# A change to a kernel

A Trainium2 kernel in raw Bass. Each change is traced through the code before it is run; then its result is given, and at the end why.

## The inputs

From the reference program:

~~~python
D_MODEL = 1024
BATCH = 1
SEQ = 512
DEPTH = 2
N_A = DEPTH // 2
N_B = DEPTH - N_A
POOL_WINDOWS = (2, 4, 8, 16)
N_GROUPS = len(POOL_WINDOWS)
GROUP_DIM = D_MODEL // N_GROUPS
N_HEADS = 8
HEAD_DIM = D_MODEL // (2 * N_HEADS)
V_DIM = 2 * HEAD_DIM
QK_WIDTH = N_HEADS * 2 * HEAD_DIM
V_WIDTH = N_HEADS * V_DIM
D_FF = 4 * D_MODEL
N_BUCKETS = 32
MAX_DISTANCE = 128
Q_BLOCK = 128
EPS = 1e-6
kernel_name = "yoco_pool_diffattn_hybrid"
_drawn_inputs = setup_inputs
def setup_inputs(seed: int = 0) -> dict:
    key = jax.random.key(seed)
    ks = jax.random.split(key, 24)
    f = jnp.float32
    nrm = lambda k, shape, sc: jax.random.normal(k, shape, f) * sc
    return {
        "x": nrm(ks[0], (BATCH, SEQ, D_MODEL), 1.0),
        "norm_mix": 1.0 + nrm(ks[1], (DEPTH, D_MODEL), 0.05),
        "norm_mlp": 1.0 + nrm(ks[2], (DEPTH, D_MODEL), 0.05),
        "pool_w": nrm(ks[3], (N_A, N_GROUPS, GROUP_DIM, GROUP_DIM), GROUP_DIM ** -0.5),
        "pool_scale": 1.0 + nrm(ks[4], (N_A, D_MODEL), 0.05),
        "kv_norm": 1.0 + nrm(ks[5], (D_MODEL,), 0.05),
        "w_kv": nrm(ks[6], (D_MODEL, QK_WIDTH + V_WIDTH), D_MODEL ** -0.5),
        "k_norm": 1.0 + nrm(ks[7], (HEAD_DIM,), 0.05),
        "rel_bias": nrm(ks[8], (N_BUCKETS, N_HEADS), 0.5),
        "w_q": nrm(ks[9], (N_B, D_MODEL, QK_WIDTH), D_MODEL ** -0.5),
        "q_norm": 1.0 + nrm(ks[10], (N_B, HEAD_DIM), 0.05),
        "lam_q1": nrm(ks[11], (N_B, HEAD_DIM), 0.1),
        "lam_k1": nrm(ks[12], (N_B, HEAD_DIM), 0.1),
        "lam_q2": nrm(ks[13], (N_B, HEAD_DIM), 0.1),
        "lam_k2": nrm(ks[14], (N_B, HEAD_DIM), 0.1),
        "subln": 1.0 + nrm(ks[15], (N_B, V_DIM), 0.05),
        "w_o": nrm(ks[16], (N_B, V_WIDTH, D_MODEL), V_WIDTH ** -0.5),
        "w_mlp_in": nrm(ks[17], (DEPTH, D_MODEL, D_FF), D_MODEL ** -0.5),
        "w_mlp_out": nrm(ks[18], (DEPTH, D_FF, D_MODEL), D_FF ** -0.5),
    }
def setup_inputs(seed=0):
    import zlib
    import numpy as np
    out = dict(_drawn_inputs(seed))
    spreads = {}
    factors = {'k_norm': 5.429,
     'q_norm': 5.02,
     'lam_k1': 3.189,
     'lam_q2': 3.628,
     'lam_k2': 5.322,
     'subln': 3.271}
    for name, (base, spread) in spreads.items():
        noise = np.random.default_rng([zlib.crc32(name.encode()), seed]).standard_normal(out[name].shape)
        drawn = base * np.exp(spread * noise) if base else spread * noise
        out[name] = __import__('jax').numpy.asarray(drawn.astype(out[name].dtype))
    for name, factor in factors.items():
        out[name] = (out[name] * factor).astype(out[name].dtype)
    return out
~~~

## The kernel

This version passes the check below. Parts that the changes do not touch are left out, as marked.

~~~python
import math
import numpy as np
import concourse.bass as bass
from concourse import mybir
from contextlib import ExitStack
D = 1024
S = 512
P = 128
KC = D // P
TT = S // P
WINDOWS = (2, 4, 8, 16)
G = len(WINDOWS)
# ... lines 13 to 23 left out
UNIT = 2048
# ... lines 25 to 31 left out
NQ, NPAIR, TH = 4, 4, S // 2
A11, A12, A22, S3, S1, S2, S4, A21 = range(8)
N_OP = 7
P1, P5, P2, P6, P3, P7, P4 = range(7)
OPERAND = (A11, S1, A12, S2, S4, S3, A22)
OUT_RAW = (1, 0, 3, 0, 2, 1, 0)
N_IN = NQ * NPAIR
def u_in(l, n):
    return U_MLP[l] + n + 7 * max(0, (n - 1) // NPAIR)
def u_out(l, q, p):
    return U_MLP[l] + min(NPAIR * q + 5, N_IN) + 7 * q + p
# ... lines 43 to 62 left out
def build_program(nc, x, norm_mix, norm_mlp, pool_w, pool_scale, kv_norm, w_kv, k_norm, rel_bias,
# ... lines 64 to 68 left out
    with ctx:
        def sb(name, shape, dt=F32):
            return ctx.enter_context(nc.sbuf_tensor(name, shape, dt))
        def sem(name):
            return ctx.enter_context(nc.semaphore(name))
        xT = sb("xT", [P, KC, S])
        raw = [sb(f"raw{i}", [P, UNIT]) for i in range(2)]
        w_high_buf = [sb(f"w_high{i}", [P, UNIT], F32R) for i in range(2)]
        w_low_buf = [sb(f"w_low{i}", [P, UNIT], F32R) for i in range(2)]
# ... lines 78 to 121 left out
        relu_buf = [region(i * S, S) for i in range(2)]
        pre = [region(at, 8 * TH).rearrange("p (s n) -> p s n", n=TH) for at in (1024, 4096)]
        ring = [region(2048 + i * S, S) for i in range(2)]
        ssum = region(3072, S)
        rexp = region(4096, S)
        kv_sq = region(6400, KC * S).rearrange("p (c t) -> p c t", c=KC)
        out_sb = region(6400, TT * D).rearrange("p (i d) -> p i d", i=TT)
        mlp_raw = [[raw[0][:, :], raw[1][:, :], region(6400, UNIT), region(6400 + UNIT, UNIT)],
                   [raw[0][:, :], raw[1][:, :]] + [xT[:, 4 * i:4 * i + 4, :].rearrange("p k n -> p (k n)") for i in range(2)]]
        a_high_flat = a_high_buf[:, :, :].rearrange("p k n -> p (k n)")
        a_low_flat = a_low_buf[:, :, :].rearrange("p k n -> p (k n)")
        def operand(flat, n, first, last=None):
            at = (n % NPAIR) * N_OP * TH
            return flat[:, at + first * TH:at + (first + 1 if last is None else last) * TH]
        x_tok = region(0, TT * D).rearrange("p (i d) -> p i d", i=TT)
        h_tok = region(4096, TT * D).rearrange("p (i d) -> p i d", i=TT)
        band_sb = region(8192, 2 * G * BAND).rearrange("p (f g n) -> p f g n", f=2, g=G)
        param_rows = region(9344, P)
        bucket_sb = region(9472, S)
        bias_rows = region(9984, REL)
        lam_sb = region(10624, 4 * HD).rearrange("p (v d) -> p v d", v=4)
        lam_junk = region(10880, HD)
        P1_AT = [0, 128, 384, 768]
        def p1(i):
            return p1_all[:, P1_AT[i]:P1_AT[i] + P * (i + 1)]
        m_high_buf, m_low_buf = a_high_buf[:, KC:2 * KC, :], a_low_buf[:, KC:2 * KC, :]
        ACT_CHUNKS, DVE_CHUNKS = (4, 5, 6, 7, 0), (1, 2, 3)
        k_hi, k_lo = a_high_buf[:, 8, :], a_low_buf[:, 8, :]
        q_hi, q_lo = a_high_buf[:, 9, :], a_low_buf[:, 9, :]
        v_hi, v_lo = a_high_buf[:, 11, :], a_low_buf[:, 11, :]
        def w_o_high(k):
            return a_high_buf[:, (10, 15)[k] if k < 2 else k, :]
        def w_o_low(k):
            return a_low_buf[:, (10, 15)[k] if k < 2 else k, :]
        AT_PLACE = [(0, 0), (1, 0), (2, 0), (1, 384)]
        AT_COLS = [512, 512, 256]
        bank = [ctx.enter_context(nc.psum_tensor(f"bank{i}", [P, S], F32)) for i in range(8)]
        O, I = bank[0:4], bank[4:8]
        tail_bank = (O[3], I[0])
        scratch_rows = nc.dram_tensor("bias_rows_by_distance", (H, REL), F32, kind="Internal").ap()
        scratch = nc.dram_tensor("bias_by_distance", (H, P, REL), F32, kind="Internal").ap()
        x_landed = [sem(f"x_landed{i}") for i in range(TT)]
        bands_landed = sem("bands_landed")
        params_landed = sem("params_landed")
        gains_landed = sem("gains_landed")
        lam_landed = sem("lam_landed")
        bias_in_landed = sem("bias_in_landed")
        w_landed = [sem(f"w_landed{i}") for i in range(4)]
        t1_landed = sem("t1_landed")
        t3_landed = sem("t3_landed")
        t4_landed = sem("t4_landed")
        bias_stored = sem("bias_stored")
        bias_spread = sem("bias_spread")
        t_landed = sem("t_landed")
        out_stored = sem("out_stored")
        w_high = sem("w_high")
        w_low = sem("w_low")
        pool_half_high = sem("pool_half_high")
        pool_half_low = sem("pool_half_low")
        mixed_high = sem("mixed_high")
        mixed_low = sem("mixed_low")
        second_v_low = sem("second_v_low")
        t1_half_low = sem("t1_half_low")
        tail_done = sem("tail_done")
        tail_taken = sem("tail_taken")
        half_high = sem("half_high")
        half_low = sem("half_low")
        pool_low = sem("pool_low")
        w_used = sem("w_used")
        consts_ready = sem("consts_ready")
        zeros_ready = sem("zeros_ready")
        const_steps = sem("const_steps")
        params_turned = sem("params_turned")
        params_ready = sem("params_ready")
        bias_done = sem("bias_done")
        bias_rows_ready = sem("bias_rows_ready")
        tok_sq = sem("tok_sq")
        tok_last_sq = sem("tok_last_sq")
        tok_rooted = sem("tok_rooted")
        tok_inverse = sem("tok_inverse")
        h_tok_ready = sem("h_tok_ready")
        xt_done = sem("xt_done")
        xt_copied = sem("xt_copied")
        mix_done = sem("mix_done")
        pool_done = sem("pool_done")
        lam_dot = sem("lam_dot")
        lam_exp = sem("lam_exp")
        lam_ready = sem("lam_ready")
        x_ready = sem("x_ready")
        h_high = sem("h_high")
        h_low = sem("h_low")
        norm_sq = sem("norm_sq")
        norm_sum = sem("norm_sum")
        norm_stat = sem("norm_stat")
        norm_reduced = sem("norm_reduced")
        norm_rooted = sem("norm_rooted")
        norm_inverse = sem("norm_inverse")
        norm_spread = sem("norm_spread")
        norm_turned = sem("norm_turned")
        rstd_ready = sem("rstd_ready")
        in_first = sem("in_first")
        z_taken = sem("z_taken")
# ... lines 224 to 227 left out
        tile_done = sem("tile_done")
        tile_taken = sem("tile_taken")
# ... lines 230 to 273 left out
        o_inverse = sem("o_inverse")
        o_spread = sem("o_spread")
        o_turned = sem("o_turned")
        o_ready = sem("o_ready")
        y_turned = sem("y_turned")
        y_copied = [sem(f"y_copied{i}") for i in range(2)]
        X_POOL = len(DVE_CHUNKS)
        X_WO = X_POOL + 8
        H_MLP, H_K, H_Q, H_O = (0, 32), 8, 16, 24
        NORM_MLP, NORM_KV = (0, 2), 1
        KV_ORDER = (4, 5, 6, 7, 0, 1, 2, 3)
        WARM_UP = 8
        POOL_UNITS = [1] + [U_HEAD + 2 + 2 * h for h in range(H)]
        landed, loads = {U_POOL: 16}, [16, 0, 0, 0]
        def count_load(key, slot, n=1):
            loads[slot] += 16 * n
            landed[key] = loads[slot]
        for l in range(2):
            for n in range(5):
                count_load(u_in(l, n), in_raw(n))
            for q in range(NQ):
                if q:
                    for n in range(4 * q + 1, min(4 * q + 5, N_IN)):
                        count_load(u_in(l, n), in_raw(n))
                count_load((l, q, "t1"), 0)
                count_load(u_out(l, q, P1), 1)
                count_load(u_out(l, q, P2), 3)
                count_load(u_out(l, q, P3), 2)
                count_load((l, q, "t3"), 1)
            if l == 0:
                HEAD_LOADS = loads[0] + 16, loads[1] + 32
                loads[0] += 16 * H
                loads[1] += 32 * H
                for u in range(U_WO, U_WO + 4):
                    count_load(u, u % 2, 2 if u == U_WO else 1)
        def kq_landed(n):
# ... lines 310 to 316 stand in the diff
            return 17 * l + n + 1
        pool_v = pool_w[0].rearrange("g (k p) n -> p g k n", p=P)
        wk_v = w_kv.rearrange("(k p) n -> p k n", p=P)
        wq_v = w_q[0].rearrange("(k p) n -> p k n", p=P)
        wo_v = w_o[0].rearrange("(k p) n -> p k n", p=P)
        win_v = [w_mlp_in[l].rearrange("(k p) n -> p k n", p=P) for l in range(2)]
        wout_v = [w_mlp_out[l].rearrange("(q k r p) n -> p q r k n", q=NQ, r=2, p=P) for l in range(2)]
        def w_out_block(l, q, row, col):
            return wout_v[l][:, q, row, :, col * S:(col + 1) * S]
        def tile3(t, k):
            return t[:, :].rearrange("p (k n) -> p k n", k=k)
        block = ctx.enter_context(nc.Block())
        @block.sync
        def _(sp):
            for i in range(TT):
                sp.dma_start(x_tok[:, i, :], x[0, i * P:(i + 1) * P, :]).then_inc(x_landed[i], 16)
            sp.dma_start(band_sb, bands).then_inc(bands_landed, 16)
            sp.dma_start(raw[0][:, :].rearrange("p (g k n) -> p g k n", g=G, k=GD // P), pool_v).then_inc(w_landed[0], 16)
            sp.dma_start(tile3(raw[1], KC), win_v[0][:, :, 0:2 * P]).then_inc(w_landed[1], 16)
            sp.dma_start(bucket_sb[0:NB, :], bucket_rows).then_inc(bias_in_landed, 16)
            sp.dma_start(rel_sb[:, :], rel_bias).then_inc(bias_in_landed, 16)
            for v, lam in enumerate((lam_q1, lam_k1, lam_q2, lam_k2)):
                sp.dma_start(lam_sb[:, v, :], lam[0:1, :].to_broadcast([P, HD])).then_inc(lam_landed, 16)
            def slot_free(u):
                sp.wait_ge(w_low, u - 1)
            def load_in(l, n):
                r = in_raw(n)
                sp.dma_start(tile3(mlp_raw[l][r], KC), win_v[l][:, :, 2 * P * n:2 * P * (n + 1)]).then_inc(w_landed[r], 16)
            def load_out(l, q, row, col, r):
                sp.dma_start(tile3(mlp_raw[l][r], NPAIR), w_out_block(l, q, row, col)).then_inc(w_landed[r], 16)
            def load_mlp(l):
                if l == 1:
                    slot_free(u_in(l, 0))
                    load_in(l, 0)
                slot_free(u_in(l, 1))
# ... lines 352 to 355 left out
                for q in range(NQ):
                    if q:
                        sp.wait_ge(w_low, u_out(l, q - 1, P3) + 1)
                        load_in(l, 4 * q + 1)
                        sp.wait_ge(w_low, u_out(l, q - 1, P7) + 1)
                        load_in(l, 4 * q + 2)
                        sp.wait_ge(w_low, u_out(l, q - 1, P2) + 1)
                        load_in(l, 4 * q + 3)
                        sp.wait_ge(w_low, u_out(l, q - 1, P4) + 1)
# ... lines 365 to 367 left out
                    if 0 < q < NQ - 1:
# ... lines 369 to 382 left out
                    if 0 < q < NQ - 1:
                        sp.wait_ge(w_low, u_in(l, 4 * q + 4) + 1)
                    load_out(l, q, 1, 1, 2)
                    sp.wait_ge(w_low, u_out(l, q, P1) + 1)
# ... lines 387 to 406 left out
            for p, half, f in ((P2, 0, 0), (P3, 0, 1), (P7, 1, 1), (P4, 1, 0)):
                for t in range(2):
                    i = 2 * half + t
                    if p == P4 and t == 1:
                        sp.wait_ge(tail_taken, 1)
                        sp.dma_start(out[0, i * P:(i + 1) * P, 0:TH], out_sb[:, i, 0:TH]).then_inc(out_stored, 16)
                        sp.wait_ge(tile_taken, taken(1, NQ - 1, p, t))
                        sp.dma_start(out[0, i * P:(i + 1) * P, TH:S], out_sb[:, i, TH:S]).then_inc(out_stored, 16)
                        continue
                    sp.wait_ge(tile_taken, taken(1, NQ - 1, p, t))
                    sp.dma_start(out[0, i * P:(i + 1) * P, f * S:(f + 1) * S], out_sb[:, i, f * S:(f + 1) * S])\
# ... lines 418 to 420 left out
        def _(pool):
# ... lines 422 to 436 left out
            def split_low(u):
                pool.wait_ge(w_high, u + 1)
                pool.tensor_tensor(w_low_buf[u % 2][:, :], raw[u % 2][:, :], w_high_buf[u % 2][:, :].bitcast(F32), ALU.subtract)\
                    .then_inc(pool_low, 1)
            def split_low_halves(h, u):
                if h:
                    pool.wait_ge(half_high, h + 1)
                    pool.tensor_tensor(w_low_buf[1][:, 0:UNIT // 2], raw[1][:, 0:UNIT // 2], w_high_buf[1][:, 0:UNIT // 2].bitcast(F32),
# ... lines 445 to 447 left out
                pool.tensor_tensor(w_low_buf[1][:, UNIT // 2:], raw[1][:, UNIT // 2:], w_high_buf[1][:, UNIT // 2:].bitcast(F32),
# ... lines 449 to 456 left out
            def add_blocks(l):
                for q in range(NQ):
                    pool.wait_ge(w_landed[0], landed[l, q, "t1"])
                    pool.dma_start(tile3(mlp_raw[l][0], NPAIR), w_out_block(l, q, 0, 1), accum_op=ALU.add).then_inc(t1_landed, 16)
                    pool.wait_ge(w_landed[1], landed[l, q, "t3"])
                    pool.dma_start(tile3(mlp_raw[l][1], NPAIR), w_out_block(l, q, 1, 1), accum_op=ALU.add).then_inc(t3_landed, 16)
                    pool.wait_ge(w_low, u_out(l, q, P6) + 1)
                    pool.dma_start(tile3(mlp_raw[l][0], NPAIR), w_out_block(l, q, 1, 0), accum_op=ALU.add).then_inc(t4_landed, 16)
# ... lines 465 to 477 left out
        def _(act):
            def split_high(u, s, landed_count, src, landing, cols=UNIT):
                act.wait_ge(landing, landed_count)
                if not isinstance(u, int) or u >= 2:
                    act.wait_ge(w_used, u - 1)
                act.activation(w_high_buf[s][:, 0:cols], src[:, 0:cols], ACT.Copy).then_inc(w_high, 1)
# ... lines 484 to 487 left out
            def split_high_first(n, landed_count):
                act.wait_ge(w_landed[1], landed_count)
                act.wait_ge(k_proj, n)
                act.activation(w_high_buf[1][:, 0:UNIT // 2], raw[1][:, 0:UNIT // 2], ACT.Copy).then_inc(half_high, 1)
            def split_high_rest(u):
                act.wait_ge(w_used, u - 1)
                act.activation(w_high_buf[1][:, UNIT // 2:], raw[1][:, UNIT // 2:], ACT.Copy).then_inc(w_high, 1)
# ... lines 495 to 509 left out
            def prep_kv(dst, gain, chunks):
                for c in chunks:
                    act.wait_ge(tile_taken, taken(0, NQ - 1, P4 if c < 4 else P7, c // 2 % 2))
# ... lines 513 to 515 left out
            def split_out(l, q, p):
                u, n = u_out(l, q, p), NQ * l + q + 1
                if p == P5:
                    act.wait_ge(t1_landed, 16 * n)
                elif p == P6:
                    act.wait_ge(t2_ready, n)
                elif p == P7:
                    act.wait_ge(t3_landed, 16 * n)
                elif p == P4:
# ... lines 525 to 527 left out
                act.wait_ge(w_used, u - 1)
                act.activation(w_high_buf[u % 2][:, :], mlp_raw[l][OUT_RAW[p]], ACT.Copy).then_inc(w_high, 1)
# ... lines 530 to 537 left out
            def operand_high(l, n, first, last):
                if n >= NPAIR:
                    act.wait_ge(w_used, u_out(l, n // NPAIR - 1, P4) + 1)
# ... lines 541 to 545 left out
            def mlp(l):
# ... lines 547 to 555 left out
                for n in range(2, N_IN):
                    if n % 4 == 0 or n == N_IN - 1:
                        split_out(l, n // NPAIR if n == N_IN - 1 else n // NPAIR - 1, P1)
# ... lines 559 to 568 left out
                    if n % 4 == 0:
                        out_quarter(l, n // NPAIR - 1)
                out_quarter(l, NQ - 1)
            def out_quarter(l, q):
                split_out(l, q, P5)
                if q == NQ - 1:
                    operands_high(l, N_IN - 1, A12)
                for p in (P2, P6, P3, P7, P4):
                    split_out(l, q, p)
                if q < NQ - 1:
# ... lines 579 to 612 left out
            act.activation(w_high_buf[0][:, 0:UNIT // 2], raw[0][:, 0:UNIT // 2], ACT.Copy).then_inc(pool_half_high, 1)
# ... lines 614 to 616 left out
            act.activation(w_high_buf[0][:, UNIT // 2:], raw[0][:, UNIT // 2:], ACT.Copy).then_inc(w_high, 1)
# ... lines 618 to 630 left out
            def kv_squares(places):
                for place in places:
                    c = KV_ORDER[place]
                    act.wait_ge(tile_taken, taken(0, NQ - 1, P4 if c < 4 else P7, c // 2 % 2))
# ... lines 635 to 638 left out
            def copy_q(n):
                act.wait_ge(w_used, U_HEAD + 1 + 2 * n)
# ... lines 641 to 644 left out
            def square_q(n):
                act.wait_ge(w_used, U_HEAD + 1 + 2 * n)
# ... lines 647 to 738 left out
            act.wait_ge(w_used, U_WO - 1)
# ... lines 740 to 761 left out
            def copy_residual(f):
                for i in (0, 2):
                    act.wait_ge(y_turned, 4 * f + i + 1)
                    act.activation(out_sb[:, i, f * S:(f + 1) * S], O[i][:, :], ACT.Copy).then_inc(y_copied[0], 1)
            mlp(1)
        @block.vector
        def _(dve):
            def f32(t):
                return t.bitcast(F32)
            def split_low(u, s, cols=UNIT, src=None):
                src = raw[s] if src is None else src
                dve.wait_ge(w_high, u + 1)
                dve.tensor_tensor(w_low_buf[s][:, 0:cols], src[:, 0:cols], f32(w_high_buf[s][:, 0:cols]), ALU.subtract)\
# ... lines 775 to 785 left out
            def norm_sums(n, chunks=range(1, KC)):
                for c in chunks:
# ... lines 788 to 790 left out
                    dve.tensor_tensor(ssum, ssum, ring[(c - 1) % 2], ALU.add).then_inc(norm_sum, 1)
            def norm_reduce(n):
                dve.wait_ge(norm_stat, n + 1)
                dve.tensor_reduce(norm_total[:, :], O[3][:, :].rearrange("p (i d) -> p i d", i=TT), mybir.AxisListType.X, ALU.add)\
# ... lines 795 to 807 left out
            def split_out(l, q, p):
                split_low(u_out(l, q, p), u_out(l, q, p) % 2, src=mlp_raw[l][OUT_RAW[p]])
            def split_t1(l, q):
                u, half = u_out(l, q, P5), UNIT // 2
                s, src = u % 2, mlp_raw[l][OUT_RAW[P5]]
                dve.wait_ge(w_high, u + 1)
                dve.tensor_tensor(w_low_buf[s][:, 0:half], src[:, 0:half], f32(w_high_buf[s][:, 0:half]), ALU.subtract).then_inc(t1_half_low, 1)
                dve.tensor_tensor(w_low_buf[s][:, half:], src[:, half:], f32(w_high_buf[s][:, half:]), ALU.subtract).then_inc(w_low, 1)
            def relu(l, n, j):
                cc = 2 * (N_IN * l + n) + j
                if j == 0:
                    dve.wait_ge(in_first, N_IN * l + n + 1)
                else:
                    dve.wait_ge(w_used, u_in(l, n) + 1)
                if cc >= 2:
                    dve.wait_ge(z_squared, cc - 1)
                dve.scalar_tensor_tensor(relu_buf[j], I[2 * (n % 2) + j][:, :], 0.0, rstd_bc, ALU.max, ALU.mult).then_inc(z_taken, 1)
            def operand_sums(l, n):
                b, m = pre[n % 2], N_IN * l + n
                dve.wait_ge(z_squared, 2 * m + 2)
                dve.tensor_tensor(b[:, S3:S1 + 1, :], b[:, A11:A22 + 1:2, :], b[:, A21:A21 + 1, :].to_broadcast([P, 2, TH]), ALU.subtract)\
                   .then_inc(s_step, 1)
                dve.wait_ge(s_step, 2 * m + 1)
                dve.scalar_tensor_tensor(b[:, S2, :], b[:, S1, :], -1.0, b[:, A11, :], ALU.mult, ALU.subtract).then_inc(s_step, 1)
                dve.wait_ge(s_step, 2 * m + 2)
                dve.scalar_tensor_tensor(b[:, S4, :], b[:, S2, :], -1.0, b[:, A12, :], ALU.mult, ALU.subtract).then_inc(s_ready, 1)
            def operand_low(l, n, first, last, count):
                dve.wait_ge(a_high, count)
                dve.tensor_tensor(operand(a_low_flat, n, first, last), pre[n % 2][:, first:last, :].rearrange("p s n -> p (s n)"),
                                  f32(operand(a_high_flat, n, first, last)), ALU.subtract).then_inc(a_low, 1)
            def operands_low(l, n, first=0):
                dve.wait_ge(s_ready, N_IN * l + n + 1)
                operand_low(l, n, first, N_OP, a_count(l, n) + (1 if first else 0))
            def block(l, row, col, t):
                if l == 0:
                    return xT[:, 4 * col + 2 * t:4 * col + 2 * t + 2, row * TH:(row + 1) * TH]
                return out_sb[:, 2 * row + t, col * S:(col + 1) * S]
# ... lines 845 to 853 stand in the diff
                src = acc[t][:, :].rearrange("p (m n) -> p m n", m=2) if l == 0 else acc[t][:, :]
                dve.tensor_tensor(x, x, src, op).then_inc(tile_taken, 1)
            def take_1(l, q, t):
                take(l, q, P1, t, O[0:2], 0, 0, ALU.add)
            def take_5(l, q, t):
                take(l, q, P5, t, O[2:4], 1, 1, ALU.subtract)
            def take_2(l, q, t):
                take(l, q, P2, t, I[2:4], 0, 0, ALU.add)
            def take_6(l, q, t):
                take(l, q, P6, t, O[0:2], 0, 1, ALU.subtract)
            def take_3(l, q, t):
# ... lines 865 to 874 stand in the diff
                    if m == 0:
                        dve.wait_ge(tail_done, 1)
# ... lines 877 to 880 stand in the diff
            def add_t2(l, q):
                t = mlp_raw[l][0]
                dve.wait_ge(w_low, u_out(l, q, P5) + 1)
                dve.wait_ge(w_landed[2], landed[u_out(l, q, P3)])
                dve.tensor_tensor(t, t, mlp_raw[l][2], ALU.add).then_inc(t2_ready, 1)
            def out_quarter(l, q):
                if q == NQ - 1:
                    operand_sums(l, N_IN - 1)
                split_t1(l, q)
                if q == NQ - 1:
                    operands_low(l, N_IN - 1, A12)
                    split_out(l, q, P2)
                    add_t2(l, q)
                    take_1(l, q, 0)
                else:
                    take_1(l, q, 0)
                    add_t2(l, q)
                    split_out(l, q, P2)
                take_1(l, q, 1)
                take_5(l, q, 0)
                take_5(l, q, 1)
                split_out(l, q, P6)
                take_2(l, q, 0)
                take_2(l, q, 1)
                split_out(l, q, P3)
                take_6(l, q, 0)
                take_6(l, q, 1)
                split_out(l, q, P7)
                take_3(l, q, 0)
                take_3(l, q, 1)
                split_out(l, q, P4)
                take_7(l, q, 0)
# ... lines 913 to 920 stand in the diff
                take_4(l, q, 0)
                if l == 0 and q == NQ - 1:
                    prep_kv(range(2, 4))
                if l == 1 and q == NQ - 1:
                    take_last()
                else:
                    take_4(l, q, 1)
                if l == 0 and q == NQ - 1:
                    split_low(U_HEAD + 1, 0, 1024)
            def prep_kv(places):
                prep_x(H_K, h_high_buf, h_low_buf, C_KV, places, KV_ORDER)
            def mlp(l):
                split_in(l, 1)
                norm_sums(NORM_MLP[l], range(1 if l == 0 else 4, KC))
                split_in(l, 2)
                norm_reduce(NORM_MLP[l])
                norm_invert(NORM_MLP[l])
                norm_keep(NORM_MLP[l])
                relu(l, 0, 0)
                relu(l, 0, 1)
                operand_sums(l, 0)
                operands_low(l, 0)
                relu(l, 1, 0)
                relu(l, 1, 1)
                for n in range(2, N_IN):
                    operand_sums(l, n - 1)
                    if n % 4 == 0 or n == N_IN - 1:
                        split_out(l, n // NPAIR if n == N_IN - 1 else n // NPAIR - 1, P1)
                    else:
                        split_in(l, n + 1)
                    operands_low(l, n - 1)
                    if l == 1 and n in (3, 4):
                        copy_residual(n - 3)
                    relu(l, n, 0)
                    if n == N_IN - 1:
                        operand_low(l, n, A11, A11 + 1, a_count(l, n))
                    relu(l, n, 1)
                    if n % 4 == 0:
                        if l == 1 and n == 4:
                            dve.wait_ge(y_copied[0], 4)
                        out_quarter(l, n // NPAIR - 1)
                out_quarter(l, NQ - 1)
            def copy_residual(f):
                for i in (1, 3):
                    dve.wait_ge(y_turned, 4 * f + i + 1)
                    dve.tensor_copy(out_sb[:, i, f * S:(f + 1) * S], O[i][:, :]).then_inc(y_copied[1], 1)
# ... lines 967 to 977 left out
            dve.tensor_tensor_reduce(out=h_tok[:, TT - 1, S:], in0=x_tok[:, TT - 1, S:], in1=x_tok[:, TT - 1, S:], scale=1.0, scalar=0.0,
                                     op0=ALU.mult, op1=ALU.add, accum_out=tok_last[:, 0:1]).then_inc(tok_last_sq, 1)
# ... lines 980 to 982 left out
            dve.tensor_tensor(tok_last[:, 1:2], tok_last[:, 0:1], tok_ss[:, TT - 1:TT], ALU.add).then_inc(tok_last_sq, 1)
# ... lines 984 to 994 left out
            def add_pooled(c):
                if c < KC - 1:
                    dve.wait_ge(pool_done, c + 1)
                else:
                    dve.wait_ge(w_used, 1)
                dve.scalar_tensor_tensor(xT[:, c, :], O[c % 4][:, :], params[:, C_PSCALE + c:C_PSCALE + c + 1], xT[:, c, :],
                                         ALU.mult, ALU.add).then_inc(x_ready, 1)
# ... lines 1002 to 1006 left out
            dve.tensor_tensor(w_low_buf[0][:, 0:UNIT // 2], raw[0][:, 0:UNIT // 2], f32(w_high_buf[0][:, 0:UNIT // 2]), ALU.subtract)\
# ... lines 1008 to 1011 left out
            dve.tensor_tensor(w_low_buf[0][:, UNIT // 2:], raw[0][:, UNIT // 2:], f32(w_high_buf[0][:, UNIT // 2:]), ALU.subtract)\
# ... lines 1013 to 1035 left out
            for b in range(2):
                dve.tensor_tensor_reduce(out=lam_junk, in0=lam_sb[:, 2 * b, :], in1=lam_sb[:, 2 * b + 1, :], scale=1.0,
                                         scalar=0.0, op0=ALU.mult, op1=ALU.add, accum_out=lam_dots[:, b:b + 1]).then_inc(lam_dot, 1)
                dve.wait_ge(lam_dot, b + 1)
            mlp(0)
            def take_v(n):
                dve.wait_ge(w_used, U_HEAD + 2 + 2 * n)
                dve.tensor_tensor(vf, I[2][:, :], rstd_bc, ALU.mult).then_inc(vf_ready, 1)
            def kq_reduce(n, b, turned, half):
                dve.wait_ge(turned, n + 1)
                dve.tensor_reduce(kq_sum_buf[:, 8 * half:8 * half + 8], b[:, :].rearrange("p (g d) -> p g d", d=HD),
                                  mybir.AxisListType.X, ALU.add).then_inc(kq_sum, 1)
            def kq_add_eps(n):
                dve.wait_ge(kq_sum, 2 * n + 2)
                dve.tensor_tensor(kq_sum_buf[:, :], kq_sum_buf[:, :], kq_eps[:, :], ALU.add).then_inc(kq_total, 1)
# ... lines 1051 to 1073 left out
            def o_sums(m, b):
                dve.wait_ge(osq_turned, m + 1)
                dve.tensor_reduce(o_sum_buf[:, :], b[:, :].rearrange("p (i d) -> p i d", i=TT), mybir.AxisListType.X, ALU.add).then_inc(o_sum, 1)
# ... lines 1077 to 1079 left out
            def scores(h, i):
# ... lines 1081 to 1084 left out
                for c in range(2):
                    j = 2 * i + c
                    t = p1(i) if c == 0 else p2_ring[i % 2][:, 0:P * (i + 1)]
                    dve.tensor_tensor_reduce(out=t, in0=O[j % 4][:, 0:P * (i + 1)], in1=bias_tile[:, P * (3 - i):S],
                                             scale=-1.0, scalar=-MASKED, op0=ALU.add, op1=ALU.min,
                                             accum_out=neg_max[:, j:j + 1]).then_inc(s_taken, 1)
            def combine(h, i):
# ... lines 1092 to 1097 left out
                dve.scalar_tensor_tensor(p1(i), p1(i), row_inv[:, 2 * i:2 * i + 1], t2, ALU.mult, ALU.add).then_inc(a_ready, 1)
# ... lines 1099 to 1116 left out
            dve.wait_ge(tile_taken, taken(0, NQ - 1, P4, 1))
            prep_kv(range(4, KC))
            prep_x(H_Q, a_high_buf, a_low_buf, C_MIX + KC)
            for step, half in enumerate((4, 2, 1)):
# ... lines 1121 to 1123 left out
                dve.tensor_tensor(kv_sq[:, 0:half, :], kv_sq[:, 0:half, :], kv_sq[:, half:2 * half, :], ALU.add).then_inc(kv_summed, 1)
            dve.wait_ge(half_high, 1)
            dve.tensor_tensor(w_low_buf[1][:, 0:UNIT // 2], raw[1][:, 0:UNIT // 2], f32(w_high_buf[1][:, 0:UNIT // 2]), ALU.subtract)\
# ... lines 1127 to 1146 left out
            dve.tensor_tensor(w_low_buf[0][:, 0:1024], raw[0][:, 0:1024], f32(w_high_buf[0][:, 0:1024]), ALU.subtract).then_inc(second_v_low, 1)
            dve.wait_ge(lam_exp, 1)
            dve.tensor_scalar(neg_lam[:, :], lam_exps[:, 1:2], lam_exps[:, 0:1], -LAMBDA_INIT, ALU.subtract, ALU.add).then_inc(lam_ready, 1)
# ... lines 1150 to 1215 left out
            for f in range(NF):
                acc = I if f == 0 else O
                for m in range(4):
                    if m < 3:
                        dve.wait_ge(out_done, 3 * f + m + 1)
                    else:
                        dve.wait_ge(w_used, U_WO + 2 * f + 2)
                    dve.tensor_tensor(xT[:, 4 * f + m, :], xT[:, 4 * f + m, :], acc[m][:, :], ALU.add).then_inc(x_ready, 1)
# ... lines 1224 to 1233 left out
        def _(pe):
            def product(acc, w_hi, w_lo, m_hi, m_lo, start, stop, onto=False):
                pe.matmul(acc, w_hi, m_hi, start=start, stop=False, skip_group_check=onto)
                pe.matmul(acc, w_hi, m_lo, start=False, stop=False, skip_group_check=onto)
                return pe.matmul(acc, w_lo, m_hi, start=False, stop=stop, skip_group_check=onto)
            def column(s, at):
                return w_high_buf[s][:, at:at + P], w_low_buf[s][:, at:at + P]
            def norm_stats(n):
                if n == NORM_KV:
                    pe.wait_ge(kv_summed, 3)
                else:
                    pe.wait_ge(norm_sum, 7 * (n // 2 + 1))
                sums = kv_sq[:, 0, :] if n == NORM_KV else ssum
                for i in range(TT):
                    last = pe.transpose(O[3][:, i * P:(i + 1) * P], sums[:, i * P:(i + 1) * P], ident[:, :])
                last.then_inc(norm_stat, 1)
            def norm_turn(n, b=O[2]):
                pe.wait_ge(norm_spread, n + 1)
                for i in range(TT):
                    last = pe.transpose(b[:, i * P:(i + 1) * P], rexp[:, i * P:(i + 1) * P], ident[:, :])
                last.then_inc(norm_turned, 1)
            def in_unit(l, n, h_base=None, hooks={}):
                u = u_in(l, n)
                pe.wait_ge(w_low, u + 1)
                for j in range(2):
                    acc = I[2 * (n % 2) + j]
                    cc = 2 * (N_IN * l + n) + j
                    if cc >= 4:
                        pe.wait_ge(z_taken, cc - 3)
                    if n >= 5 and n % 4 == 1:
                        pe.wait_ge(tile_taken, taken(l, n // 4 - 1, P2, j))
                    for kc in range(KC):
                        if h_base is not None and j == 0:
                            pe.wait_ge(h_low, h_base + kc + 1)
                        if (j, kc) in hooks:
                            hooks[j, kc]()
                        w_hi, w_lo = column(u % 2, kc * 2 * P + j * P)
                        last = product(acc[:, :], w_hi, w_lo, h_high_buf[:, kc, :], h_low_buf[:, kc, :], kc == 0, kc == KC - 1)
                    last.then_inc(in_first if j == 0 else w_used, 1)
            def out_product(l, q, p, acc, fresh):
                u = u_out(l, q, p)
                if p == P5:
                    pe.wait_ge(t1_half_low, NQ * l + q + 1)
                else:
# ... lines 1278 to 1286 stand in the diff
                    elif p == P2:
                        pe.wait_ge(z_taken, 2 * (N_IN * l + 4 * q + 3) + t + 1)
                    elif p == P6:
                        pe.wait_ge(tile_taken, taken(l, q, P1, t))
                    elif p == P3:
                        pe.wait_ge(tile_taken, taken(l, q, P5, t))
# ... lines 1293 to 1299 stand in the diff
                    for k in range(NPAIR):
                        n = NPAIR * q + k
                        start, stop = fresh and k == 0, k == NPAIR - 1
                        if p == P5 and t == 0 and k == 2:
                            pe.wait_ge(w_low, u + 1)
                        if p == P1:
                            pe.wait_ge(a_low, a_count(l, n))
                        elif n == N_IN - 1:
                            pe.wait_ge(a_low, a_count(l, n) + 1)
                        a_hi, a_lo = operand(a_high_flat, n, OPERAND[p]), operand(a_low_flat, n, OPERAND[p])
                        if l == 0:
                            for m in range(2):
                                last = product(acc[t][:, m * TH:(m + 1) * TH], *column(u % 2, k * S + (2 * t + m) * P), a_hi, a_lo,
                                               start and m == 0, stop and m == 1, not fresh)
                        else:
                            tile, w = slice(t * P, (t + 1) * P), slice(k * S, (k + 1) * S)
                            last = product(acc[t][:, :], a_hi[:, tile], a_lo[:, tile], w_high_buf[u % 2][:, w], w_low_buf[u % 2][:, w],
                                           start, stop, not fresh)
                    if t == 0:
                        last.then_inc(tile_done, 1)
                last.then_inc(w_used, 1)
            def last_tile(u):
                tile = slice(P, 2 * P)
                for m in range(2):
                    for k in range(NPAIR):
                        a_hi, a_lo = operand(a_high_flat, N_IN - NPAIR + k, A22), operand(a_low_flat, N_IN - NPAIR + k, A22)
                        w = slice(k * S + m * TH, k * S + (m + 1) * TH)
                        last = product(tail_bank[m][:, m * TH:(m + 1) * TH], a_hi[:, tile], a_lo[:, tile], w_high_buf[u % 2][:, w], w_low_buf[u % 2][:, w],
                                       k == 0, k == NPAIR - 1)
                    if m == 0:
                        last.then_inc(tail_done, 1)
                return last
            def out_quarter(l, q):
                out_product(l, q, P1, O[0:2], True)
                out_product(l, q, P5, O[2:4], True)
                out_product(l, q, P2, I[2:4], True)
# ... lines 1336 to 1342 stand in the diff
                for n in range(2, N_IN):
                    in_unit(l, n)
                    if l == 1 and n in (2, 3):
                        turn_stream(n - 2)
                    if n >= 4 and n % 4 == 0:
                        out_quarter(l, n // NPAIR - 1)
                out_quarter(l, NQ - 1)
            def turn_stream(f):
                pe.wait_ge(x_ready, X_WO + 8)
                pe.wait_ge(rstd_ready, NORM_MLP[1] + 1)
                for i in range(TT):
                    if f:
                        pe.wait_ge(y_copied[i % 2], i // 2 + 1)
                    for m in range(4):
                        last = pe.transpose(O[i][:, m * P:(m + 1) * P], xT[:, 4 * f + m, i * P:(i + 1) * P], ident[:, :])
                    last.then_inc(y_turned, 1)
            pe.wait_ge(zeros_ready, 1)
            for _ in range(WARM_UP):
                pe.matmul(I[3][:, :], a_high_buf[:, 0, 0:P], a_high_buf[:, 0, :], start=True, stop=True)
            pe.wait_ge(consts_ready, 1)
            for i in range(TT):
                pe.wait_ge(x_landed[i], 16)
                for c in range(KC):
                    if i == TT - 1 and c == KC - 1:
                        pe.wait_ge(params_ready, 1)
                    last = pe.transpose(bank[c][:, i * P:(i + 1) * P], x_tok[:, i, c * P:(c + 1) * P], ident[:, :])
                last.then_inc(xt_done, 1)
                if i == TT - 2:
                    pe.wait_ge(params_landed, 16 * 4)
                    pe.wait_ge(gains_landed, 16 * 3)
                    pe.transpose(I[3][:, (TT - 1) * P:(TT - 1) * P + N_PARAM], param_rows[0:N_PARAM, :], ident[0:N_PARAM, 0:N_PARAM])\
                      .then_inc(params_turned, 1)
            pe.wait_ge(bands_landed, 16)
            pe.wait_ge(params_ready, 1)
            def mix(c):
# ... lines 1378 to 1389 left out
            def pool_group(g, second=lambda: None):
                pe.wait_ge(mixed_low, 2 * g + 2)
                for c in (2 * g, 2 * g + 1):
# ... lines 1393 to 1398 left out
                    for kc in range(GD // P):
                        w_hi, w_lo = column(0, (2 * g + kc) * GD + (c % 2) * P)
                        last = product(O[c % 4][:, :], w_hi, w_lo, m_high_buf[:, 2 * g + kc, :], m_low_buf[:, 2 * g + kc, :],
                                       kc == 0, kc == GD // P - 1)
                    last.then_inc(pool_done if c < KC - 1 else w_used, 1)
# ... lines 1404 to 1420 left out
            def project(u, s, at, acc, hi, lo, done, places=range(KC), ready=None, order=range(KC)):
                for place in places:
# ... lines 1423 to 1426 left out
                    last = product(acc[:, :], w_hi, w_lo, hi[:, kc, :], lo[:, kc, :], place == 0, place == KC - 1)
# ... lines 1428 to 1479 left out
            def values(h, acc):
                pe.wait_ge(at_low, 3 * h + 3)
                for j in range(TT):
                    b, at = AT_PLACE[j]
                    n = S - j * P
                    last = product(acc[:, j * P:S], v_hi[:, j * P:(j + 1) * P], v_lo[:, j * P:(j + 1) * P],
# ... lines 1486 to 1494 left out
            project(U_HEAD, 1, 1024, I[1], a_high_buf, a_low_buf, w_used, range(6, KC), ready=H_Q)
# ... lines 1496 to 1499 left out
            project(U_HEAD + 1, 0, 0, I[2], h_high_buf, h_low_buf, w_used, range(7, KC), order=KV_ORDER)
# ... lines 1501 to 1506 left out
            def head(h, first):
# ... lines 1508 to 1512 left out
                project(None, 1, 1024, I[1], a_high_buf, a_low_buf, w_used)
# ... lines 1514 to 1528 left out
                project(None, 0, 0, I[2], h_high_buf, h_low_buf, w_used, range(7 if first else 5, KC))
# ... lines 1530 to 1537 left out
            def wo_part(u, q, f, kks, banks=range(4)):
                acc = I if f == 0 else O
                for kk in kks:
                    k = 4 * q + kk
                    pe.wait_ge(h_low, H_O + k + 1)
                    for m in banks:
# ... lines 1544 to 1548 left out
                        last = product(acc[m][:, :], w_hi, w_lo, w_o_high(k), w_o_low(k), k == 0, k == KC - 1)
# ... lines 1550 to 1553 left out
            wo_part(U_WO, 0, 0, range(4)).then_inc(w_used, 1)
# ... lines 1555 to 1568 left out
            wo_part(U_WO + 1, 1, 0, [3]).then_inc(w_used, 1)
            wo_part(U_WO + 2, 0, 1, range(2, 4), [1, 2, 3])
            wo_part(U_WO + 2, 0, 1, range(4), [0]).then_inc(w_used, 1)
            pe.wait_ge(w_low, U_WO + 4)
            wo_part(U_WO + 3, 1, 1, range(4)).then_inc(w_used, 1)
# ... lines 1574 to 1588 left out
~~~

## The check

Each version is built for the chip and then run in the instruction-level simulator with its race detector on. The run must end, and the outputs must be finite and agree with the reference within bounds. A version can fail by a data race, a semaphore race, a deadlock, NaN or inf, wrong values, a read of memory that it has not written, or a refusal by the build. The simulator fills memory that was never written with NaN and refuses most reads of bytes that still belong to an earlier tile.

## Change 1, to the kernel above

~~~diff
--- before.py
+++ after.py
@@ -157,7 +157,6 @@
         AT_COLS = [512, 512, 256]
         bank = [ctx.enter_context(nc.psum_tensor(f"bank{i}", [P, S], F32)) for i in range(8)]
         O, I = bank[0:4], bank[4:8]
-        tail_bank = (O[3], I[0])
         scratch_rows = nc.dram_tensor("bias_rows_by_distance", (H, REL), F32, kind="Internal").ap()
         scratch = nc.dram_tensor("bias_by_distance", (H, P, REL), F32, kind="Internal").ap()
         x_landed = [sem(f"x_landed{i}") for i in range(TT)]
@@ -310,7 +309,7 @@
             return HEAD_LOADS[1] + 32 * n
         def v_landed(n):
             return HEAD_LOADS[0] + 16 * n
-        TAKEN = [(p, t) for p in (P1, P5, P2, P6, P3, P7) for t in range(2)] + [("c21", 0), ("c21", 1), (P4, 0), (P4, 1)]
+        TAKEN = [(p, t) for p in (P1, P5, P2, P6, P3, P7, P4) for t in range(2)]
         def taken(l, q, p, t):
             return len(TAKEN) * (NQ * l + q) + TAKEN.index((p, t)) + 1
         def a_count(l, n):
@@ -845,9 +844,9 @@
             def take(l, q, p, t, acc, row, col, op):
                 count = taken(l, q, p, t)
                 if t == 0:
-                    dve.wait_ge(tile_done, 7 * (NQ * l + q) + (P7 if p == "c21" else p) + 1)
+                    dve.wait_ge(tile_done, 7 * (NQ * l + q) + p + 1)
                 else:
-                    dve.wait_ge(w_used, u_out(l, q, P7 if p == "c21" else p) + 1)
+                    dve.wait_ge(w_used, u_out(l, q, p) + 1)
                 if count > 2:
                     dve.wait_ge(tile_taken, count - 2)
                 x = block(l, row, col, t)
@@ -865,10 +864,8 @@
                 take(l, q, P3, t, O[2:4], 0, 1, ALU.subtract)
             def take_7(l, q, t):
                 take(l, q, P7, t, O[0:2], 1, 1, ALU.subtract)
-            def take_c21(l, q, t):
-                take(l, q, "c21", t, O[0:2], 1, 0, ALU.add)
             def take_4(l, q, t):
-                take(l, q, P4, t, O[2:4], 1, 0, ALU.add)
+                take(l, q, P4, t, O[0:2], 1, 0, ALU.add)
             def take_last():
                 for m in range(2):
                     cols = slice(m * TH, (m + 1) * TH)
@@ -877,7 +874,7 @@
                         dve.wait_ge(tile_taken, taken(1, NQ - 1, P4, 1) - 2)
                     else:
                         dve.wait_ge(w_used, u_out(1, NQ - 1, P4) + 1)
-                    dve.tensor_tensor(out_sb[:, 3, cols], out_sb[:, 3, cols], tail_bank[m][:, cols], ALU.add).then_inc(tail_taken if m == 0 else tile_taken, 1)
+                    dve.tensor_tensor(out_sb[:, 3, cols], out_sb[:, 3, cols], O[1][:, cols], ALU.add).then_inc(tail_taken if m == 0 else tile_taken, 1)
             def add_t2(l, q):
                 t = mlp_raw[l][0]
                 dve.wait_ge(w_low, u_out(l, q, P5) + 1)
@@ -913,8 +910,6 @@
                 take_7(l, q, 1)
                 if q < NQ - 1:
                     split_in(l, 4 * q + 5)
-                take_c21(l, q, 0)
-                take_c21(l, q, 1)
                 if l == 0 and q == NQ - 1:
                     split_low(U_HEAD, 1)
                     prep_kv(range(2))
@@ -1278,9 +1273,9 @@
                     pe.wait_ge(w_low, u + 1)
                 for t in range(2):
                     if p == P1 and q:
-                        pe.wait_ge(tile_taken, taken(l, q - 1, "c21", t))
+                        pe.wait_ge(tile_taken, taken(l, q - 1, P4, t))
                     elif p == P5 and q:
-                        pe.wait_ge(tile_taken, taken(l, q - 1, P4, t))
+                        pe.wait_ge(tile_taken, taken(l, q - 1, P3, t))
                     elif p == P1 and l == 1:
                         pe.wait_ge(y_copied[0], 4)
                         pe.wait_ge(y_copied[1], 4)
@@ -1293,9 +1288,9 @@
                     elif p == P7:
                         pe.wait_ge(tile_taken, taken(l, q, P6, t))
                     elif p == P4:
-                        pe.wait_ge(tile_taken, taken(l, q, P3, t))
+                        pe.wait_ge(tile_taken, taken(l, q, P7, t))
                     if l == 1 and q == NQ - 1 and p == P4 and t == 1:
-                        last = last_tile(u)
+                        last = last_tile(u, acc[t])
                         continue
                     for k in range(NPAIR):
                         n = NPAIR * q + k
@@ -1318,14 +1313,14 @@
                     if t == 0:
                         last.then_inc(tile_done, 1)
                 last.then_inc(w_used, 1)
-            def last_tile(u):
+            def last_tile(u, b):
                 tile = slice(P, 2 * P)
                 for m in range(2):
                     for k in range(NPAIR):
                         a_hi, a_lo = operand(a_high_flat, N_IN - NPAIR + k, A22), operand(a_low_flat, N_IN - NPAIR + k, A22)
                         w = slice(k * S + m * TH, k * S + (m + 1) * TH)
-                        last = product(tail_bank[m][:, m * TH:(m + 1) * TH], a_hi[:, tile], a_lo[:, tile], w_high_buf[u % 2][:, w], w_low_buf[u % 2][:, w],
-                                       k == 0, k == NPAIR - 1)
+                        last = product(b[:, m * TH:(m + 1) * TH], a_hi[:, tile], a_lo[:, tile], w_high_buf[u % 2][:, w], w_low_buf[u % 2][:, w],
+                                       False, k == NPAIR - 1, True)
                     if m == 0:
                         last.then_inc(tail_done, 1)
                 return last
@@ -1336,7 +1331,7 @@
                 out_product(l, q, P6, O[0:2], False)
                 out_product(l, q, P3, O[2:4], False)
                 out_product(l, q, P7, O[0:2], False)
-                out_product(l, q, P4, O[2:4], True)
+                out_product(l, q, P4, O[0:2], False)
             def mlp(l):
                 in_unit(l, 0, h_base=H_MLP[l])
                 in_unit(l, 1, hooks={(0, 4): lambda: norm_stats(NORM_MLP[l]), (1, 4): lambda: norm_turn(NORM_MLP[l])})
~~~

### Trace

1. The hunks, in order.
 - `tail_bank = (O[3], I[0])` is deleted.
 - `TAKEN` loses `("c21", 0)` and `("c21", 1)`, going from 16 entries per quarter to 14.
 - `take` loses its `"c21"` mapping onto P7 in the `tile_done` and `w_used` waits.
 - `take_c21` is removed, and `take_4` reads `O[0:2]` instead of `O[2:4]`.
 - `take_last` reads `O[1][:, cols]` for both halves.
 - The two `take_c21` calls go from the vector `out_quarter`.
 - The PE waits change: P1 of the next quarter waits on P4's take, P5 on P3's take, P4 on P7's take.
 - `last_tile` receives `acc[t]` and writes both halves there, with `start` False and `onto` True.
 - P4 goes to `O[0:2]` with `fresh` False.

2. Is the arithmetic the same? Before, the (1,0) block received `O[0:2]` after P7 (`take_c21`, ADD) and then a fresh P4 from `O[2:4]` (ADD). Now P4 is summed onto `O[0:2]` and one ADD takes the total. Tile t, row 1 and col 0 match. P6 and P7 already accumulate there with `fresh` False, so P4's addition is of the same kind. The sums are equal up to rounding.

3. Are the accumulate bits right? P1 is fresh. In layer 1 its k=0 matmul has `start` over the full 512 columns. In layer 0 `start and m == 0` clears the bank, and m=1 overwrites with clear bits, then sets them. The Trainium skill's PSUM page says a matmul without `first_mm` adds where the bit is set, and that vector accesses leave the bits alone. P6, P7 and P4 have `start` False, so they add. In `last_tile`, m=0 writes columns 0:256 and m=1 columns 256:512 of `O[1]`, all False, all with bits set by P1. `stop` at k=3 of m=0 changes nothing, and `onto` skips the group check. The values are sound.

4. Does P4 overwrite sums that `take_7` still reads? PE waits `taken(l, q, P7, t)` before tile t. For q=0, l=0 that is TAKEN index 10 for t=0, plus 1, so 11; for t=1 it is 12. `take_7(l, q, t)` gives exactly those increments. P4 cannot start on a tile before its take.

5. Do the bank releases match? P1 of quarter q waits `taken(l, q - 1, P4, t)`, the last reader of `O[t]`. P5 of quarter q waits `taken(l, q - 1, P3, t)`, now the last reader of `O[2+t]`, since P4 has left those banks. Both are exact. The users of O after `mlp(0)` stand partly in omitted lines and are not judged.

6. Do the counters stay aligned? Each quarter now makes 14 takes: P1, P5, P2, P6, P3, P7, P4, two each, in the order of the calls (1,5,2,6,3,7,4). Middle trip, l=0, q=2: P3 t=0 is 28+8+1 = 37, and DVE has made 28+8 takes before it. Last quarter, l=1, q=3: the base is 98, P4 t=0 is 111 and P4 t=1 is 112. `take_last` gives one to `tail_taken` and one to `tile_taken`, reaching 112. `tile_done` uses `p + 1`, with P4 = 6, after P7 = 5. Counts agree.

7. Can the waits form a cycle? PE's P4 needs `w_low` for P4 and both `take_7` steps. DVE issues `split_out(l, q, P4)`, `take_7` twice, then `split_in(l, 4 * q + 5)`. For q=0 that split is `u_in` offset 12, while P4 is offset 11. If its high split follows the printed pattern `w_used, u - 1`, it needs units through offset 10, P7, which is done. `split_in` itself is left out. For l=0, q=3 `prep_kv(range(2))` takes chunks 4 and 5, which hang on P7 takes, already made. No cycle appears.

8. Is the earlier content of the (1,0) block safe when `take_last` updates it? At m=0 DVE waits `taken(1, NQ - 1, P4, 1) - 2`, that is 110, the P7 t=1 take. The last writer of `out_sb[:, 3, 0:256]` is quarter 2's P4 t=1, count 98, below 110. This closes, as does the store's `tail_taken` wait.

9. What runs beside the m=0 half of `take_last`? For l=1, q=3, P4, t=1, PE executes `last_tile(u, acc[t])` with `b = O[1]`.
 - m=0: four k trips of three matmuls, into `O[1][:, 0:256]`; the last one raises `tail_done` to 1.
 - m=1: twelve more matmuls into `O[1][:, 256:512]`, issued with no wait between. PE waits for nothing from DVE here.
 - DVE: `dve.wait_ge(tail_done, 1)`, then `tile_taken` 110, then `tensor_tensor` reads `O[1][:, 0:256]`.

 The read begins when the twelve matmuls into the same bank start, and nothing makes either side hold off. The columns are disjoint, but the bank and all four quadrants are shared.

10. Does disjointness of columns save it? The PSUM page says no. A TensorE write and a VectorE read on one bank and quadrant at once collide, even on disjoint columns, and the hardware does not arbitrate. Its rule is to guard by bank, not by address. In the kernel above, the halves lay in `O[3]` and `I[0]`, so the m=0 read touched a bank PE was not writing. Folding both into `O[1]` removes that separation while keeping the early `tail_done` signal.

11. Could DVE be late enough to miss the m=1 matmuls? Before `take_last` it does `take_4(l, q, 0)`, which waits `tile_done` after P4 t=0, earlier than the twelve matmuls of m=0. That is one 512-column add on bank `O[0]`, so DVE is expected at `tail_done` in time. Even if it were late, no semaphore orders the read against the m=1 writes. The m=1 read of `O[1][:, 256:512]` waits `w_used` for P4 and is ordered.

12. Is tile 0 of P4 exposed in the same way? PE writes `O[1]` for t=1 while DVE reads `O[0]` for t=0; these are different banks. The other takes follow the same pattern. Only the last tile is at fault.

13. Weighing: sums, bits, counts and bank releases hold. The one fault is in the final quarter of layer 1, where `tail_done` lets VectorE read `O[1]` during TensorE's m=1 writes to that bank. The forecast is a PSUM bank conflict reported as a data race, with no earlier failure in the printed lines.

Verdict before the run: it fails with a data race (chance of passing: 6 in 100).

### Result

The version failed with a data race.

~~~text
PsumBankConflict: PSUM bank conflict (core 0): DVE READ(bank1) and the earlier PE WRITE(bank1) both use PSUM bank 1, partitions 0-31, and nothing orders them: the earlier instruction is PE instruction #5102 and engine DVE is only synchronized with PE instructions through #5090.
Prior Instruction I-8034 :  PE Matmult out=[dt.float32@bank1_set+256:[[512, 128], [1, 256]]] in=[dt.float32r@w_high0_set+1792:[[2048, 128], [1, 256]], dt.float32r@a_low_buf_set+6016:[[8192, 128], [1, 128]]] start_tensor_calc=False stop_tensor_calc=True tile_size=(128, 128) tile_position=(0, 0)  update:S[w_used]++1
Current Instruction I-3064 : DVE TensorTensor wait:S[tile_taken]>=110 out=[dt.float32@work_set+9472:[[11008, 128], [1, 256]]] in=[dt.float32@work_set+9472:[[11008, 128], [1, 256]], dt.float32@bank1_set:[[512, 128], [1, 256]]] op=AluOpType.add  update:S[tail_taken]++1
~~~

## Trying a fix

Step 9 found it: PE #5102, the last m=1 matmul at `bank1_set+256`, is unordered with the m=0 read that raises `tail_taken`. DVE is synchronized only through #5090, twelve matmuls earlier. PE must wait for that read before m=1, which keeps the early half and its store.

~~~diff
--- before.py
+++ after.py
@@ -1317,4 +1317,6 @@
                 tile = slice(P, 2 * P)
                 for m in range(2):
+                    if m == 1:
+                        pe.wait_ge(tail_taken, 1)
                     for k in range(NPAIR):
                         a_hi, a_lo = operand(a_high_flat, N_IN - NPAIR + k, A22), operand(a_low_flat, N_IN - NPAIR + k, A22)
~~~

The m=0 read follows `tail_done`, and the m=1 matmuls now follow the `tail_taken` increment of that read, so accesses to `O[1]` alternate. The risk is a cycle, but DVE reaches the read after P4 tile 0 and m=0, both issued before the new wait. `tail_taken` still rises once, and the store's wait is unchanged. Only the final half and its store remain behind the reported instruction, so a hidden second fault is unlikely. Chance of passing: 93 in 100.

The patched version passed the check.

The pass confirms that `pe.wait_ge(tail_taken, 1)` cures the fault and brings no deadlock in the simulator; it was not run on a chip. It gives up the m=1 matmuls' overlap with the m=0 read and keeps P4 on `O[0:2]`. "PE must wait" is too strong: a `w_used` wait before that read would also order it. "Only the final half and its store remain" is false: `sp.wait_ge(tail_taken, 1)` puts the first half's store there too.

## Why change 1 failed

The deciding rule is the one that the Trainium skill's PSUM page gives: guard by bank and quadrant, not by address. Before the change, `tail_bank = (O[3], I[0])` protected the early read, since m=1 wrote another bank. A chip would be harmed too wherever the accesses overlap: the page gives error status 1004 and wrong read data. That is not run.

The trace in hindsight. The forecast was right. Step 9 decided it, by following what PE issues after `tail_done`, and step 10 supplied the rule that disjoint columns do not help. Step 7 rested on left-out lines for `split_in` and its high split, and step 5 set aside later users of O in omitted lines. The failing run reports only the race, so it does not settle step 3's accumulation values. The patched version does support them in the simulator: it keeps P4 on `O[0:2]` without a fresh start, both halves of the last tile in `O[1]` included.

To carry over. When a change merges PSUM destinations that a kernel drains in halves, check whether the early signal lets VectorE or ScalarE read the bank while TensorE still writes other columns of it in the same quadrants; a semaphore after the first half does not cover the second half's matmuls.
